# A change to a kernel

A Trainium2 kernel in Tile for eight cores. Each change is traced through the code before it is run; then its result is given, and at the end why.

## The inputs

From the reference program:

~~~python
D_MODEL = 1024
BATCH = 1
SEQ = 512
DEPTH = 1
EPS = 1e-6
POOL_WINDOWS = (2, 4, 8, 16)
POOL_GROUPS = 4
POOL_WIDTH = D_MODEL // 2
POOL_GROUP_DIM = POOL_WIDTH // POOL_GROUPS
DN_HEADS = 8
DN_HEAD_DIM = 128
DN_WIDTH = DN_HEADS * DN_HEAD_DIM
CONV_WIDTH = 4
CHUNK = 64
PEER_HEADS = 8
N_KEYS = 128
N_EXPERTS = N_KEYS * N_KEYS
PEER_TOPK = 16
PEER_HALF = 128
PEER_QUERY_DIM = 2 * PEER_HALF
PEER_BLOCK = 64
SPLIT_POINTS = (
    POOL_WIDTH,
    POOL_WIDTH + 3 * DN_WIDTH,
    POOL_WIDTH + 4 * DN_WIDTH,
    POOL_WIDTH + 4 * DN_WIDTH + DN_HEADS,
    POOL_WIDTH + 4 * DN_WIDTH + 2 * DN_HEADS,
    POOL_WIDTH + 4 * DN_WIDTH + 2 * DN_HEADS + D_MODEL,
)
IN_COLS = POOL_WIDTH + 4 * DN_WIDTH + 2 * DN_HEADS + 2 * D_MODEL
kernel_name = "hybrid_pool_deltanet_peer_block"
_drawn_inputs = setup_float32
def setup_float32(seed: int = 0) -> dict:
    key = jax.random.key(0)
    ks = jax.random.split(key, 20)
    f32 = jnp.float32
    def nrm(k, shape, scale):
        return scale * jax.random.normal(k, shape, f32)
    def gain(k, shape):
        return 1.0 + 0.05 * jax.random.normal(k, shape, f32)
    dt = jnp.exp(jax.random.uniform(ks[7], (DEPTH, DN_HEADS), f32, math.log(1e-3), math.log(1e-1)))
    dt_bias = dt + jnp.log(-jnp.expm1(-dt))
    a_log = jnp.log(jax.random.uniform(ks[8], (DEPTH, DN_HEADS), f32, 1.0, 16.0))
    return {
        "x": jax.random.normal(ks[0], (BATCH, SEQ, D_MODEL), f32),
        "mix_norm_w": gain(ks[1], (DEPTH, D_MODEL)),
        "w_in": nrm(ks[2], (DEPTH, D_MODEL, IN_COLS), D_MODEL ** -0.5),
        "pool_w": nrm(ks[3], (DEPTH, POOL_GROUPS, POOL_GROUP_DIM, POOL_GROUP_DIM), POOL_GROUP_DIM ** -0.5),
        "pool_scale": 1.0 + 0.1 * jax.random.normal(ks[4], (DEPTH, POOL_WIDTH), f32),
        "conv_w": nrm(ks[5], (DEPTH, CONV_WIDTH, 3 * DN_WIDTH), CONV_WIDTH ** -0.5),
        "a_log": a_log,
        "dt_bias": dt_bias,
        "dn_norm_w": gain(ks[6], (DEPTH, DN_HEAD_DIM)),
        "w_pool_up": nrm(ks[9], (DEPTH, POOL_WIDTH, D_MODEL), POOL_WIDTH ** -0.5),
        "w_dn_up": nrm(ks[10], (DEPTH, DN_WIDTH, D_MODEL), DN_WIDTH ** -0.5),
        "w_mix_out": nrm(ks[11], (DEPTH, D_MODEL, D_MODEL), D_MODEL ** -0.5),
        "ffn_norm_w": gain(ks[12], (DEPTH, D_MODEL)),
        "peer_w_query": nrm(ks[13], (DEPTH, D_MODEL, PEER_HEADS * PEER_QUERY_DIM), D_MODEL ** -0.5),
        "peer_keys_1": nrm(ks[14], (DEPTH, PEER_HEADS, N_KEYS, PEER_HALF), PEER_HALF ** -0.5),
        "peer_keys_2": nrm(ks[15], (DEPTH, PEER_HEADS, N_KEYS, PEER_HALF), PEER_HALF ** -0.5),
        "peer_down": nrm(ks[16], (DEPTH, N_EXPERTS, D_MODEL), D_MODEL ** -0.5),
        "peer_up": nrm(ks[17], (DEPTH, N_EXPERTS, D_MODEL), PEER_HEADS ** -0.5),
        "final_norm_w": gain(ks[18], (D_MODEL,)),
    }
def setup_float32(seed=0):
    import zlib
    import numpy as np
    out = dict(_drawn_inputs(seed))
    spreads = {}
    factors = {}
    for name, (base, spread) in spreads.items():
        noise = np.random.default_rng([zlib.crc32(name.encode()), seed]).standard_normal(out[name].shape)
        drawn = base * np.exp(spread * noise) if base else spread * noise
        out[name] = __import__('jax').numpy.asarray(drawn.astype(out[name].dtype))
    for name, factor in factors.items():
        out[name] = (out[name] * factor).astype(out[name].dtype)
    return out
def setup_inputs():
    return {k: jnp.asarray(v).astype(jnp.bfloat16) for k, v in setup_float32(0).items()}
~~~

## The kernel

This version passes the check below. Parts that the changes do not touch are left out, as marked.

~~~python
from collections import deque
import ml_dtypes
import numpy as np
import concourse.bass as bass
import concourse.tile as tile
from concourse import mybir
from concourse.kernels.custom_comms.mesh import tile_mesh_einops_device
F32 = mybir.dt.float32
BF = mybir.dt.bfloat16
U32 = mybir.dt.uint32
ALU = mybir.AluOpType
ACT = mybir.ActivationFunctionType
AX = mybir.AxisListType
ET = mybir.EngineType
NC = 8
GROUPS = [list(range(NC))]
T = 512
D = 1024
TO = T // NC
EPS = 1e-6
NEG = -3.0e38
RECTS = ((0, 1, 16), (1, 1, 8), (2, 2, 5), (4, 4, 3), (8, 8, 1))
NCAND = sum(n * m for _, n, m in RECTS)
LEVELS = (2, 4, 8, 16, 32, 64, 128)
def input_shard_spec():
    return {}
def const_tables():
    i = np.arange(128)
    def bd(b):
        return (i[:, None] // b == i[None, :] // b).astype(np.float32)
    cb = [bd(b) - bd(b // 2) for b in LEVELS]
    triu = (i[:, None] <= i[None, :]).astype(np.float32)
# ... lines 33 to 43 left out
    pt = pt.transpose(0, 2, 1, 3).reshape(NC * 128, 384)
    return (pt.astype(ml_dtypes.bfloat16), np.concatenate(cb, 1).astype(ml_dtypes.bfloat16),
            np.concatenate(cf, 1).astype(np.float32), sel.astype(ml_dtypes.bfloat16))
def kernel(tc: tile.TileContext, ins: dict, outs: list) -> None:
    with tc.manual_schedule(engines={ET.PE, ET.Activation, ET.DVE}):
        body(tc, ins, outs)
def body(tc, ins, outs):
    nc = tc.nc
    out = outs[0][0]
    pid = nc.partition_id()
    V, S, G, PE = nc.vector, nc.scalar, nc.gpsimd, nc.tensor
    act = S.activation
# ... lines 56 to 59 left out
    t_sel = nc.inline_tensor(c_sel, name="c_sel")
    x_d = ins["x"][0]
    w_in = ins["w_in"][0].rearrange("(k p) n -> p k n", p=128)
    with tc.tile_pool(name="cst", bufs=1) as cst, \
         tc.tile_pool(name="ps", bufs=5, space=bass.MemoryType.PSUM) as psp, \
         tc.tile_pool(name="ps2", bufs=3, space=bass.MemoryType.PSUM) as psq:
        def pst(shape=(128, 512), dt=F32):
            return psp.tile(list(shape), dt, name="ps", tag="ps")
        s2 = tc.tile_pool(name="s2", bufs=1, side="right")
        s2p = s2.__enter__()
        e1_cm = tc.tile_pool(name="e1", bufs=1, side="right")
        e1 = e1_cm.__enter__()
        sw = tc.tile_pool(name="sw", bufs=1, side="right")
        swp = sw.__enter__()
        ep_cm = tc.tile_pool(name="ep", bufs=1)
        ep = ep_cm.__enter__()
        ident = cst.tile([128, 128], BF, name="ident")
        ones_b = cst.tile([128, 512], BF, name="ones_b")
        ones_m = ones_b[:, 0:128]
        V.memset(ones_b[:], 1.0)
        rows = e1.tile([8, 128], BF, name="rows")
        rowc = e1.tile([12, 128], BF, name="rowc")
        rows2 = e1.tile([21, 128], BF, name="rows2")
        x_sb = e1.tile([128, 4, D], BF, name="x_sb", tag="x_sb")
        wh = {key: e1.tile([128, 8, n], BF, name="wh", tag=f"wh{key}")
              for key, n in (("K", 128), ("V", 128), ("Q", 128), ("Z", 128), ("0", 128), ("1", 128), ("P", 66))}
        adt = ep.tile([128, 2], BF, name="adt")
        S.dma_start(out=rows[:], in_=ins["mix_norm_w"][0].rearrange("(k p) -> k p", p=128))
        W2, WF, PSC, DNW = 0, 8, 16, 20
        for i in range(4):
            nc.sync.dma_start(out=x_sb[:, i, :], in_=x_d[i * 128:(i + 1) * 128, :])
        with tc.manual_schedule(engines={ET.Pool}):
            G.memset(ident[:], 1.0)
            G.affine_select(out=ident[:], in_=ident[:], compare_op=ALU.is_equal, fill=0.0,
                            base=0, pattern=[[-1, 128]], channel_multiplier=1)
            G.dma_start(out=adt[:, 0:1], in_=ins["a_log"][0:1, bass.ds(pid, 1)].partition_broadcast(128))
            G.dma_start(out=adt[:, 1:2], in_=ins["dt_bias"][0:1, bass.ds(pid, 1)].partition_broadcast(128))
            for j in range(3):
                G.dma_start(out=rowc[4 * j:4 * j + 4, :],
                            in_=ins["conv_w"][0][:, bass.ds(pid * 128 + 1024 * j, 128)])
            Pz = ep.tile([128, 7, 4, 64], F32, name="Pz")
            G.memset(Pz[:].rearrange("p a b c -> p (a b c)"), 0.0)
        S.preload_act_table_set("natural_log_exp_and_others")
        HB = 512
        def ldw(key, c, o=0, n=128):
            nc.sync.dma_start(out=wh[key][:, :, o:o + n], in_=w_in[:, :, bass.ds(c, n)])
        ldw("P", pid * 64, 0, 64)
        ldw("P", pid + HB + 4096, 64, 1)
        ldw("P", pid + HB + 4104, 65, 1)
        ldw("K", pid * 128 + HB + 1024)
        cf = ep.tile([128, 2, 128], F32, name="cf")
        nc.sync.dma_start(out=cf[:].rearrange("p a b -> p (a b)"), in_=t_f[:, :])
        triu_f, nu = cf[:, 0, :], cf[:, 1, :]
        ldw("Q", pid * 128 + HB)
        mk = ep.tile([128, 7, 128], BF, name="mk")
        nc.sync.dma_start(out=mk[:].rearrange("p a b -> p (a b)"), in_=t_mk[:, :])
        ldw("V", pid * 128 + HB + 2048)
        ldw("Z", pid * 128 + HB + 3072)
        for j in range(2):
            ldw(str(j), pid * 128 + HB + 4112 + 1024 * j)
        ptab = ep.tile([128, 3, 128], BF, name="ptab")
        nc.sync.dma_start(out=ptab[:].rearrange("p a b -> p (a b)"), in_=t_pt[bass.ds(pid * 128, 128), :])
        G.dma_start(out=rows2[W2:W2 + 8, :], in_=ins["ffn_norm_w"][0].rearrange("(k p) -> k p", p=128))
        G.dma_start(out=rows2[WF:WF + 8, :], in_=ins["final_norm_w"].rearrange("(k p) -> k p", p=128))
        G.dma_start(out=rows2[PSC:PSC + 4, :], in_=ins["pool_scale"][0].rearrange("(k p) -> k p", p=128))
        G.dma_start(out=rows2[DNW:DNW + 1, :], in_=ins["dn_norm_w"][0:1, :])
        downT = cst.tile([128, 8, 16, 128], BF, name="downT")
        hT = cst.tile([128, 8, TO], F32, name="hT")
        x2 = cst.tile([128, 8, 8, TO], BF, name="x2")
        xn2 = cst.tile([128, 8, TO], BF, name="xn2")
        eps_t = cst.tile([128, 1], F32, name="eps_t")
        epq = cst.tile([128, 1], F32, name="epq")
        e16 = cst.tile([128, 1], F32, name="e16")
        wq = cst.tile([128, 8, 256], BF, name="wq")
        keysT = cst.tile([128, 2, 128], BF, name="keysT")
        sel = cst.tile([128, TO], BF, name="sel")
# ... lines 136 to 138 left out
        TT = [ep.tile([128, 384], BF, name=f"TT{n}") for n in range(4)]
        Tm = [t_[:, 0:128] for t_ in TT]
        Tt = [t_[:, 128:256] for t_ in TT]
        dnup = swp.tile([128, 8, D], BF, name="dnup")
        plup = swp.tile([128, 4, D], BF, name="plup")
        plw = swp.tile([64, 8, 128], BF, name="plw")
        mixw = swp.tile([128, 8, D], BF, name="mixw")
        xo = s2p.tile([TO, D], BF, name="xo")
        kst = s2p.tile([128, 2, 128], BF, name="kst")
        dn_d = ins["peer_down"][0].rearrange("(a b) d -> a b d", b=128)
        dsts = {}
        def load_dn(q4, ap):
            nc.sync.dma_start(out=ap, in_=dn_d[:, bass.ds(pid * 16 + q4, 1), :].rearrange("a b d -> a (b d)"))
            dsts[q4] = ap
        def load_early():
            nc.sync.dma_start(out=dnup[:], in_=ins["w_dn_up"][0].rearrange("(k p) n -> p k n", p=128))
            nc.sync.dma_start(out=mixw[:], in_=ins["w_mix_out"][0].rearrange("(k p) n -> p k n", p=128))
            xa = e1.tile([128, 4, D], BF, name="xa", tag="x_sb")
            for q4 in range(4):
                load_dn(q4, xa[:, q4, :])
            nc.sync.dma_start(out=wq[:], in_=ins["peer_w_query"][0].rearrange("(k p) n -> p k n", p=128)[:, :, bass.ds(pid * 256, 256)])
        def load_wh():
            for q4, key in enumerate("KQVZ01"):
                t_ = e1.tile([128, 8, 128], BF, name="xw", tag=f"wh{key}")
                load_dn(4 + q4, t_[:].rearrange("p k c -> p (k c)"))
        nc.sync.dma_start(out=plup[:], in_=ins["w_pool_up"][0].rearrange("(k p) n -> p k n", p=128))
        nc.sync.dma_start(out=plw[:], in_=ins["pool_w"][0].rearrange("g (h p) d -> p (g h) d", p=64))
        nc.sync.dma_start(out=xo[:], in_=x_d[bass.ds(pid * TO, TO), :])
        nc.sync.dma_start(out=kst[:, 0:1, :], in_=ins["peer_keys_1"][0].rearrange("h k c -> k h c")[:, bass.ds(pid, 1), :])
        nc.sync.dma_start(out=kst[:, 1:2, :], in_=ins["peer_keys_2"][0].rearrange("h k c -> k h c")[:, bass.ds(pid, 1), :])
        nc.sync.dma_start(out=sel[:], in_=t_sel[bass.ds(pid * 128, 128), :])
        pend = deque()
        nxt_unit = [0]
        def bg(n, engs="VA", pool="q", lag=1):
            for u in range(n):
# ... lines 174 to 177 left out
                if pool == "q":
                    p = psq.tile([128, 4, 128], BF, name="psd", tag="psd")
                else:
                    p = pst([128, 4, 128], BF)
                for k in range(4):
                    kk = 4 * hh + k
                    PE.transpose(p[:, k, :], dst[:, kk * 128:(kk + 1) * 128], ident[:])
                def evac(e, p=p, q4=q4, hh=hh):
                    (V.tensor_copy if e == "V" else S.copy)(downT[:, 4 * hh:4 * hh + 4, q4, :], p[:])
                pend.append((evac, engs[nxt_unit[0] % len(engs)]))
                nxt_unit[0] += 1
                while len(pend) > lag:
                    f, e = pend.popleft()
                    f(e)
        def bg_flush():
            while pend:
                f, e = pend.popleft()
                f(e)
        def warm(n):
            for _ in range(n):
                p = psq.tile([128, 512], F32, name="psd", tag="psd")
                PE.matmul(p[:], ones_m, ones_b[:], start=True, stop=True)
        vecs = e1.tile([128, 8], F32, name="vecs")
        vecc = e1.tile([128, 12], F32, name="vecc")
        vec2 = cst.tile([128, 21], F32, name="vec2")
        ss1 = e1.tile([128, 4], F32, name="ss1")
        rs1 = e1.tile([128, 4], F32, name="rs1")
        mh = ep.tile([128, 4], F32, name="mh")
        V.memset(mh[:], -0.5)
        xT = e1.tile([128, 8, T], BF, name="xT")
        pre = e1.tile([128, 3, T + 4], BF, name="pre")
        V.memset(pre[:, :, 0:4], 0.0)
        bin1 = ep.tile([128, 8, 3, TO], BF, name="bin1")
        bout1 = s2p.tile([128, 8, 3, TO], BF, name="bout1")
        V.memset(bin1[64:128, :, 2, :], 0.0)
        def ssq(i, a):
            junk = e1.tile([128, D], BF, name="junk", tag="scr", bufs=2)
            if a:
                act(junk[:], x_sb[:, i, :], ACT.Square, accum_out=ss1[:, i:i + 1])
            else:
                V.scalar_tensor_tensor(junk[:], x_sb[:, i, :], 1.0, x_sb[:, i, :], ALU.mult, ALU.mult,
                                       accum_out=ss1[:, i:i + 1])
        xb = {}
        def xtr(i):
            half, i2 = divmod(i, 2)
            for kk in range(2):
                if i2 == 0:
                    xb[half, kk] = pst([128, 4, 256], BF)
                for k in range(4):
                    PE.transpose(xb[half, kk][:, k, i2 * 128:(i2 + 1) * 128],
                                 x_sb[:, i, (4 * kk + k) * 128:(4 * kk + k + 1) * 128], ident[:])
        def xevac(half, engs="VAVAVAVA"):
            for e, kx in zip(engs, (0, 4, 1, 5, 2, 6, 3, 7)):
                dst = xT[:, kx, half * 256:(half + 1) * 256]
                src = xb[half, kx // 4][:, kx % 4, :]
                if e == "V":
                    V.tensor_scalar(dst, src, vecs[:, kx:kx + 1], None, ALU.mult)
                else:
                    act(dst, src, ACT.Copy, scale=vecs[:, kx:kx + 1])
        def rows_t(src, n, dst):
            p = psq.tile([128, n], BF, name="psd", tag="psd")
            PE.transpose(p[:], src[:], ident[:n, :n])
            V.tensor_copy(dst[:], p[:])
        warm(4)
        xtr(0)
        for n in range(4):
            V.tensor_copy(TT[n][:, 0:256].rearrange("p (a c) -> p a c", a=2), ident[:].unsqueeze(1).to_broadcast([128, 2, 128]))
        ssq(0, False)
        ssq(1, True)
        warm(1)
        rows_t(rows, 8, vecs)
        xtr(1)
        xevac(0)
        warm(1)
        xtr(2)
        warm(1)
        xtr(3)
        xevac(1, "VAVAVAVV")
        ssq(2, False)
        ssq(3, True)
        rows_t(rowc, 12, vecc)
        act(rs1[:], ss1[:], ACT.Ln, scale=1.0 / D, bias=eps_t[:])
        act(rs1[:], rs1[:], ACT.Exp, scale=-0.5)
        diag = e1.tile([128, 12, 128], BF, name="diag")
        def build_diag(j, eng):
            eng.tensor_tensor(diag[:, 4 * j:4 * j + 4, :], ident[:].unsqueeze(1).to_broadcast([128, 4, 128]),
                              vecc[:, 4 * j:4 * j + 4].unsqueeze(2).to_broadcast([128, 4, 128]), ALU.mult)
        build_diag(1, G)
        build_diag(0, G)
        build_diag(2, G)
        load_early()
        bag = {}
        pba = pst([128, 4, 66])
        def pba_mm(n):
            for k in range(8):
                PE.matmul(pba[:, n, :], xT[:, k, n * 128:(n + 1) * 128], wh["P"][:, k, :], start=k == 0, stop=k == 7)
        def proj_items(key, wkey, pool=None):
            def one(k):
                if k == 0:
                    bag[key] = pst([128, T]) if pool else psq.tile([128, T], F32, name="psd", tag="psd")
                PE.matmul(bag[key][:], wh[wkey][:, k, :], xT[:, k, :], start=k == 0, stop=k == 7)
            return [lambda k=k: one(k) for k in range(8)]
        def conv_items(key, j, pool=None):
            def one(t):
                if t == 0:
                    bag[key] = pst([128, T]) if pool else psq.tile([128, T], F32, name="psd", tag="psd")
                PE.matmul(bag[key][:], diag[:, 4 * j + t, :], pre[:, j, 1 + t:1 + t + T], start=t == 0, stop=t == 3)
            return [lambda t=t: one(t) for t in range(4)]
        def run(fs):
            for f in fs:
                f()
        warm(2)
        pba_mm(0)
        pba_mm(1)
        warm(2)
        pba_mm(2)
        pba_mm(3)
        adf = ep.tile([128, 2], F32, name="adf")
        ba = ep.tile([128, 4, 2], F32, name="ba")
        plT = ep.tile([128, 4, 64], BF, name="plT")
        beta = ep.tile([128, 4], F32, name="beta")
        al = ep.tile([128, 4], F32, name="al")
        ab = ep.tile([128, 4], F32, name="ab")
        gg = ep.tile([128, 4], F32, name="gg")
        ea = ep.tile([128, 1], F32, name="ea")
        rs1b = e1.tile([128, 4, 128], BF, name="rs1b")
        rs1c = e1.tile([128, 4, 128], BF, name="rs1c")
        rs1e = e1.tile([128, 4], F32, name="rs1e")
        V.tensor_copy(rs1b[:], rs1[:].unsqueeze(2).to_broadcast([128, 4, 128]))
        V.tensor_tensor(rs1e[:], rs1[:], rs1b[:, :, 0], ALU.subtract)
        V.tensor_copy(rs1c[:], rs1e[:].unsqueeze(2).to_broadcast([128, 4, 128]))
        V.tensor_copy(adf[:], adt[:])
        V.tensor_tensor(ba[:], pba[:, :, 64:66], rs1[:].unsqueeze(2).to_broadcast([128, 4, 2]), ALU.mult)
        V.tensor_scalar(al[:], ba[:, :, 1], adf[:, 1:2], None, ALU.add)
        V.scalar_tensor_tensor(ab[:], al[:], -1.0, al[:], ALU.mult, ALU.min)
        run(proj_items("k", "K", 1))
# ... lines 314 to 320 left out
        rsb = e1.tile([128, T], F32, name="rsb")
        act(rsb[:], prs[:], ACT.Copy)
        act(ea[:], adf[:, 0:1], ACT.Exp)
        act(ab[:], ab[:], ACT.Exp)
# ... lines 325 to 327 left out
        def evac_pre(j, p):
            V.tensor_tensor(pre[:, j, 4:], p[:], rsb[:], ALU.mult)
        def f2(name):
            return ep.tile([128, T], F32, name=name, tag="f2", bufs=4)
        def tanh_half(p):
            th = f2("th")
            act(th[:], p[:], ACT.Tanh, scale=0.5)
            return th
        QT = ep.tile([128, T], BF, name="QT")
        KT = ep.tile([128, T], BF, name="KT")
        VT = ep.tile([128, T], BF, name="VT")
        evac_pre(1, bag["k"])
        V.scalar_tensor_tensor(gg[:], al[:], 0.0, ab[:], ALU.max, ALU.add)
        V.tensor_scalar(gg[:], gg[:], ea[:], -1.0, ALU.mult, ALU.mult)
        gbc = f2("gbc")
        V.tensor_copy(gbc[:].rearrange("p (n c) -> p n c", n=4), gg[:].unsqueeze(2).to_broadcast([128, 4, 128]))
        V.tensor_tensor(plT[:], pba[:, :, 0:64], rs1[:].unsqueeze(2).to_broadcast([128, 4, 64]), ALU.mult)
        V.tensor_scalar(beta[:], beta[:], 1.0, None, ALU.add)
        V.reciprocal(beta[:], beta[:])
        run(conv_items("ck", 1, 1))
# ... lines 348 to 351 left out
        pgc = psq.tile([128, 4], F32, name="psd", tag="psd")
# ... lines 353 to 356 left out
        ngc = ep.tile([128, 4], F32, name="ngc")
# ... lines 358 to 360 left out
        Eb = ep.tile([128, T], BF, name="Eb")
        for n in range(4):
            c = slice(n * 128, (n + 1) * 128)
            V.scalar_tensor_tensor(Eu[:, c], pgb[:, c], ngc[:, n:n + 1], nu, ALU.add, ALU.min)
        V.scalar_tensor_tensor(KT[:], thk[:], 1.0, pck[:], ALU.add, ALU.mult)
        act(Eb[:], Eu[:], ACT.Exp)
        egc = ep.tile([128, T], BF, name="egc")
        glast = ep.tile([128, 4], F32, name="glast")
        sqk = ep.tile([128, T], BF, name="sqk", tag="sq", bufs=2)
        act(sqk[:], KT[:], ACT.Square)
        pkk = pst()
        for n in range(4):
            c = slice(n * 128, (n + 1) * 128)
            PE.matmul(pkk[:, c], KT[:, c], KT[:, c], start=True, stop=True)
        run(vi[4:8])
# ... lines 376 to 378 left out
        def m4(a):
            return a.unsqueeze(1).to_broadcast([128, 4, 128])
        def v4(a):
            return a.rearrange("p (n c) -> p n c", c=128)
        Lt = ep.tile([128, T], BF, name="Lt")
        Lof = ep.tile([128, 7, T], BF, name="Lof")
        V.tensor_tensor(Lt[:], pkk[:], Eb[:], ALU.mult)
        ksum = ep.tile([128, 4], F32, name="ksum")
        r2k = ep.tile([128, 4], F32, name="r2k")
        nb2 = ep.tile([128, 4], F32, name="nb2")
        rk = ep.tile([128, 4], F32, name="rk")
        vsc = ep.tile([128, 4], F32, name="vsc")
        def lof(eng, li):
            eng.tensor_tensor(v4(Lof[:, li, :]), v4(Lt[:]), m4(mk[:, li, :]), ALU.mult)
# ... lines 393 to 395 left out
        act(egc[:], pgb[:], ACT.Exp)
        V.tensor_scalar(ksum[:], pks[:], 4.0 * EPS, None, ALU.add)
        V.reciprocal(r2k[:], ksum[:])
        V.scalar_tensor_tensor(nb2[:], r2k[:], -1.0, beta[:], ALU.mult, ALU.mult)
        V.tensor_copy(glast[:], pgb[:].rearrange("p (n c) -> p n c", c=128)[:, :, 127])
        G.tensor_tensor(rk[:], ksum[:], mh[:], ALU.pow)
        work = deque()
        def pe_item(f):
            work.append((True, f))
        def x_item(f):
            work.append((False, f))
        def fill(n):
            while work and (n > 0 or not work[0][0]):
                is_pe, f = work.popleft()
                f()
                n -= is_pe
        Pb = Pz[:].rearrange("p a b c -> p (a b c)").bitcast(BF).rearrange("p (a b c) -> p a b c", a=7, b=4)
        bank = {}
        def half(a, par, w):
            return a.rearrange("p (g two w) -> p g two w", two=2, w=w)[:, :, par, :]
        def both(n, w):
            a = TT[n][:, 0:2 * (128 + w)].rearrange("p (a c) -> p a c", a=2)[:, :, 0:128]
            return a.rearrange("p a (g two w) -> p a g two w", two=2, w=w)[:, :, :, 0, :]
        def first(li, pair):
            w, last = LEVELS[li] // 2, li == len(LEVELS) - 1
            for n in pair:
                bank[n] = pst([128, 256])
                PE.matmul(bank[n][:, 0:64], Lof[:, li, n * 128:(n + 1) * 128], half(Tm[n], 0, w), start=True, stop=True)
            for n in pair:
                dst = half(Pb[:, li, n, :], 0, w)
                src = bank[n][:, 0:64].rearrange("p (g w) -> p g w", w=w)
                if n < 2:
                    V.tensor_scalar(dst, src, nb2[:, n:n + 1], None, ALU.mult)
                else:
                    act(dst, src, ACT.Copy, scale=nb2[:, n:n + 1])
        def second(li, pair):
            w, last = LEVELS[li] // 2, li == len(LEVELS) - 1
            for n in pair:
                Pn = Pb[:, li, n, :]
                o = [bank[n][:, 128 + 64 * x:192 + 64 * x] for x in range(2)]
                for x in range(1 if last else 0, 2):
                    if n >= 2:
                        PE.matmul(o[x], ident[:], half((Tm, Tt)[x][n], x, w), start=True, stop=False)
                    if x == 0:
                        PE.matmul(o[0], Tt[n], half(Pn, 0, w), start=n < 2, stop=True)
                    else:
                        PE.matmul(o[1], Pn, half(Tt[n], 1, w), start=n < 2, stop=True)
            for n in pair:
                if last:
                    dst = half(Tt[n], 1, w)
                    src = bank[n][:, 192:256].rearrange("p (g w) -> p g w", w=w)
                else:
                    dst = both(n, w)
                    src = bank[n][:, 128:256].rearrange("p (a g w) -> p a g w", a=2, w=w)
                if n < 2:
                    V.tensor_tensor(dst, src, dst, ALU.add)
                else:
                    act(dst, src, ACT.Copy)
        QD = ep.tile([128, T], BF, name="QD")
        At = ep.tile([128, T], BF, name="At")
        Kd = ep.tile([128, T], BF, name="Kd")
        Kb = ep.tile([128, T], BF, name="Kb")
        Vb = ep.tile([128, T], BF, name="Vb")
        kd = ep.tile([128, 4], F32, name="kd")
        be = ep.tile([128, 4], F32, name="be")
        egl = ep.tile([128, 4], F32, name="egl")
        sqq = ep.tile([128, T], BF, name="sqq", tag="sq", bufs=2)
        zz = ep.tile([128, T], BF, name="zz")
        og = ep.tile([128, T], BF, name="og")
        xoT = s2p.tile([128, 8, TO], BF, name="xoT")
        def f_small():
            act(be[:], ngc[:], ACT.Exp, scale=-1.0)
            act(egl[:], glast[:], ACT.Exp)
            V.tensor_tensor(be[:], be[:], nb2[:], ALU.mult)
            V.tensor_tensor(kd[:], glast[:], ngc[:], ALU.add)
            act(kd[:], kd[:], ACT.Exp)
        def psq_tr(key, src, dt=BF):
            bag[key] = p = psq.tile([128, T], dt, name="psd", tag="psd")
            for n in range(4):
                c = slice(n * 128, (n + 1) * 128)
                PE.transpose(p[:, c], src[:, c], ident[:])
        def f_q3():
            V.scalar_tensor_tensor(QT[:], bag["thq"][:], 1.0, bag["q2"][:], ALU.add, ALU.mult)
            G.tensor_tensor(QD[:], QT[:], egc[:], ALU.mult)
            G.tensor_scalar(sqq[:], QT[:], 128.0 * 128.0 * EPS, 0.0, ALU.mult, ALU.add)
            G.tensor_tensor(sqq[:], sqq[:], QT[:], ALU.mult)
        def f_v3():
            V.scalar_tensor_tensor(VT[:], bag["thv"][:], 1.0, bag["cv"][:], ALU.add, ALU.mult)
            V.scalar_tensor_tensor(vsc[:], rk[:], 0.5, beta[:], ALU.mult, ALU.mult)
        def f_vt2(n):
            c = slice(n * 128, (n + 1) * 128)
            act(Vb[:, c], bag["vt"][:, c], ACT.Copy, scale=vsc[:, n:n + 1])
        def f_kt2(n):
            c = slice(n * 128, (n + 1) * 128)
            if n:
                act(Kb[:, c], bag["kt"][:, c], ACT.Copy, scale=be[:, n:n + 1])
            if n < 3:
                act(Kd[:, c], bag["kt"][:, c], ACT.Copy, scale=kd[:, n:n + 1])
        def f_at():
            bag["at"] = p = psq.tile([128, T], F32, name="psd", tag="psd")
            for n in range(4):
                c = slice(n * 128, (n + 1) * 128)
                PE.matmul(p[:, c], KT[:, c], QT[:, c], start=True, stop=True)
        def f_at2():
            V.tensor_tensor(At[:], bag["at"][:], Eb[:], ALU.mult)
        def f_vecs():
            p = psq.tile([128, 21], BF, name="psd", tag="psd")
            PE.transpose(p[:], rows2[:], ident[:21, :21])
            V.tensor_copy(vec2[:], p[:])
            V.tensor_scalar(vec2[:, DNW:DNW + 1], vec2[:, DNW:DNW + 1], 0.5, None, ALU.mult)
        def raw(key):
            t_ = f2("f2t")
            V.tensor_tensor(t_[:], bag[key][:], rsb[:], ALU.mult)
            bag[key + "f"] = t_
        def f_gate(j):
            act(bin1[:, :, j, :], bag[f"g{j}f"][:].rearrange("p (s t) -> p s t", s=8), ACT.Tanh, scale=0.5)
        def f_pool():
            bag["pool"] = p = psq.tile([64, T], F32, name="psd", tag="psd")
            for n in range(4):
                c = slice(n * 128, (n + 1) * 128)
                PE.matmul(p[:, c], plT[:, n, :], ptab[:, min(n, 1), :], start=True, stop=n == 0)
                if n:
                    PE.matmul(p[:, c], plT[:, n - 1, :], ptab[:, 2, :], start=False, stop=True)
        def f_xo():
            pxo = psq.tile([128, 8, TO], BF, name="psd", tag="psd")
            for k in range(8):
                PE.transpose(pxo[:, k, :], xo[:, k * 128:(k + 1) * 128], ident[:TO, :TO])
            V.tensor_copy(xoT[:], pxo[:])
        def f_keys():
            pkt = psq.tile([128, 2, 128], BF, name="psd", tag="psd")
            for half_ in range(2):
                PE.transpose(pkt[:, half_, :], kst[:, half_, :], ident[:])
            S.copy(keysT[:], pkt[:])
        def seq(pes, xs):
            xs = dict(xs)
            for i, f in enumerate(pes):
                pe_item(f)
                if i in xs:
                    x_item(xs[i])
        def later(f, *a):
            return lambda: f(*a)
        work.extend((True, f) for f in [lambda: psq_tr("kt", KT)])
        x_item(f_small)
        seq(conv_items("q2", 0), {1: later(f_kt2, 0), 2: later(f_kt2, 1)})
        x_item(lambda: bag.update(thq=tanh_half(bag["q2"])))
        x_item(lambda: evac_pre(2, bag["v"]))
        seq(proj_items("z", "Z"), {0: later(f_kt2, 2), 2: f_q3, 3: later(f_kt2, 3)})
        seq(conv_items("cv", 2), {})
        x_item(lambda: bag.update(thv=tanh_half(bag["cv"])))
        x_item(later(raw, "z"))
        pe_item(f_at)
        pe_item(f_pool)
        x_item(f_v3)
        x_item(lambda: bag.update(thz=tanh_half_s(bag["zf"])))
        pe_item(lambda: psq_tr("vt", VT))
        x_item(lambda: S.copy(bin1[0:64, :, 2, :], bag["pool"][:].rearrange("p (s t) -> p s t", s=8)))
        x_item(f_at2)
        pe_item(f_vecs)
        for n in range(4):
            x_item(later(f_vt2, n))
        x_item(lambda: V.scalar_tensor_tensor(zz[:], bag["thz"][:], 1.0, bag["zf"][:], ALU.add, ALU.mult))
        seq(proj_items("g0", "0"), {})
        seq(proj_items("g1", "1"), {1: later(raw, "g0"), 2: later(f_gate, 0)})
        x_item(later(raw, "g1"))
        x_item(later(f_gate, 1))
        pe_item(f_xo)
        pe_item(f_keys)
        def tanh_half_s(t_):
            th = f2("thz")
            act(th[:], t_[:], ACT.Tanh, scale=0.5)
            return th
        PA, PB = (0, 2), (1, 3)
        for li in range(len(LEVELS)):
# ... lines 569 to 573 left out
            if li == 0:
                evac_pre(0, bag["q"])
            fill(2 if li else 1)
            second(li, PA)
            first(li, PB)
            fill(2)
        second(len(LEVELS) - 1, PB)
        Wt = [None] * 4
        for n in range(1, 4):
            c = slice(n * 128, (n + 1) * 128)
            pw = pst([128, 128])
            PE.matmul(pw[:], Kb[:, c], Tt[n], start=True, stop=True)
            t_ = ep.tile([128, 128], BF, name="Wt", tag=f"Wt{n}")
            act(t_[:], pw[:], ACT.Copy)
            Wt[n] = t_
        St = ep.tile([128, 128], F32, name="St")
        Sb = None
        oS = ep.tile([128, 3 * 128], F32, name="oS")
        osq = ep.tile([128, T], BF, name="osq", tag="sq2", bufs=1)
        rob = ep.tile([128, T], BF, name="rob", tag="sq3", bufs=1)
        def pv_start(n):
            p = pst([128, 128])
            PE.matmul(p[:], Tt[n], Vb[:, n * 128:(n + 1) * 128], start=True, stop=n == 0)
            return p
        def onorm(c, po, part):
            if part == 0:
                bag["pn"] = pn = psq.tile([128, T], F32, name="psd", tag="psd")
                PE.matmul(pn[:, c], ones_m, sqq[:, c], start=True, stop=False)
                PE.matmul(pn[:, c], ones_m, osq[:, c], start=False, stop=True)
                return
            ro = f2("ro")
            act(ro[:, c], bag["pn"][:, c], ACT.Ln, scale=1.0 / 128, bias=epq[:])
            act(rob[:, c], ro[:, c], ACT.Exp, scale=-0.5)
            V.scalar_tensor_tensor(rob[:, c], rob[:, c], vec2[:, DNW:DNW + 1], zz[:, c], ALU.mult, ALU.mult)
            V.tensor_tensor(og[:, c], po, rob[:, c], ALU.mult)
        def left():
            return len([1 for w_ in work if w_[0]])
        while work and (left() > 14 or not work[0][0]):
            fill(1)
        pvn = pv_start(0)
        for n in range(4):
            c = slice(n * 128, (n + 1) * 128)
            po = pst([128, 128])
            if n:
                PE.matmul(pvn[:], Wt[n][:], Sb[:], start=False, stop=True)
                PE.matmul(po[:], Sb[:], QD[:, c], start=True, stop=False)
            vn = ep.tile([128, 128], BF, name="vn", tag="vn", bufs=2)
            V.tensor_copy(vn[:], pvn[:])
            if n < 3:
                pvn = pv_start(n + 1)
            if n == 3:
                onorm(slice(0, 384), oS[:], 0)
            else:
                fill(2)
            if n < 3:
                pkv = pst([128, 128])
                PE.matmul(pkv[:], Kd[:, c], vn[:], start=True, stop=True)
            PE.matmul(po[:], vn[:], At[:, c], start=n == 0, stop=True)
            if n < 3:
                Sn = ep.tile([128, 128], BF, name="Sb", tag="Sb2", bufs=2)
                if n == 0:
                    V.tensor_copy(Sn[:], pkv[:])
                    S.copy(St[:], pkv[:])
                else:
                    V.scalar_tensor_tensor(Sn[:], St[:], egl[:, n:n + 1], pkv[:], ALU.mult, ALU.add)
                    V.scalar_tensor_tensor(St[:], St[:], egl[:, n:n + 1], pkv[:], ALU.mult, ALU.add)
                Sb = Sn
                act(osq[:, c], po[:], ACT.Square)
                act(oS[:, c], po[:], ACT.Copy)
                fill(100 if n == 2 else 4)
                if n == 2:
                    S.preload_act_table_set("natural_log_exp_and_others")
                    tile_mesh_einops_device(tc, bout1[:].rearrange("p s j t -> p s (j t)"),
                                            bin1[:].rearrange("p s j t -> p (s j t)"),
                                            rearrange="R p (S c) -> S p R c", replica_groups=GROUPS)
        onorm(slice(0, 384), oS[:], 1)
        act(osq[:, 384:], po[:], ACT.Square)
        load_wh()
        onorm(slice(384, 512), po[:], 0)
        ypT = s2p.tile([128, 4, TO], BF, name="ypT")
        pyp = pst([128, 4, TO])
        for g in range(4):
            for h in range(2):
                PE.matmul(pyp[:, g, :], plw[:, 2 * g + h, :], bout1[0:64, 2 * g + h, 2, :], start=h == 0, stop=h == 1)
        onorm(slice(384, 512), po[:], 1)
        V.tensor_tensor(ypT[:], pyp[:], vec2[:, PSC:PSC + 4].unsqueeze(2).to_broadcast([128, 4, TO]), ALU.mult)
        oT = s2p.tile([128, 8, TO], BF, name="oT")
        tile_mesh_einops_device(tc, oT[:], og[:], rearrange="R p (S c) -> S p R c", replica_groups=GROUPS)
        ep_cm.__exit__(None, None, None)
        late_cm = tc.tile_pool(name="late", bufs=1, reuse_waits="tile")
        lp = late_cm.__enter__()
        aT = lp.tile([128, 16, 4, 8, TO // 4], BF, name="aT")
        grs = [lp.tile([128, 8, 16, TO // 4], BF, name=f"gr{i}") for i in range(4)]
        def h4(a, h):
            return a[:, 4 * h:4 * h + 4]
        for q4 in range(10, 16):
            ap = grs[(q4 - 10) // 2][:].rearrange("p r j t -> p (r j t)")[:, (q4 % 2) * D:(q4 % 2) * D + D]
# ... lines 671 to 676 left out
        ya = s2p.tile([128, 8, TO], F32, name="ya", tag="sf", bufs=2)
        V.scalar_tensor_tensor(ya[:], bout1[:, :, 0, :], 1.0, pya[:], ALU.add, ALU.mult)
        yb = s2p.tile([128, 8, TO], F32, name="yb", tag="sf", bufs=2)
        mg = s2p.tile([128, 8, TO], BF, name="mg")
        for h in range(2):
            pyb = pst([128, 4, TO])
            for m in range(4 * h, 4 * h + 4):
                for k in range(8):
                    PE.matmul(pyb[:, m - 4 * h, :], dnup[:, k, m * 128:(m + 1) * 128], oT[:, k, :], start=k == 0, stop=k == 7)
            V.scalar_tensor_tensor(h4(yb, h), h4(bout1, h)[:, :, 1, :], 1.0, pyb[:], ALU.add, ALU.mult)
            V.tensor_tensor(h4(mg, h), h4(yb, h), h4(ya, h), ALU.add)
        hsq = s2p.tile([128, 8, TO], BF, name="hsq")
        hw = s2p.tile([128, 8, TO], F32, name="hw", tag="sf", bufs=2)
        for h in range(2):
            ph = pst([128, 4, TO])
            for m in range(4 * h, 4 * h + 4):
                for k in range(8):
                    PE.matmul(ph[:, m - 4 * h, :], mixw[:, k, m * 128:(m + 1) * 128], mg[:, k, :], start=k == 0, stop=k == 7)
            V.scalar_tensor_tensor(h4(hT, h), ph[:], 0.5, h4(xoT, h), ALU.mult, ALU.add)
            act(h4(hsq, h), h4(hT, h), ACT.Square)
            V.tensor_tensor(h4(hw, h), h4(hT, h), vec2[:, W2 + 4 * h:W2 + 4 * h + 4].unsqueeze(2).to_broadcast([128, 4, TO]), ALU.mult)
        bg(2, "AV", "p")
        pss = pst([128, TO])
        for k in range(8):
            PE.matmul(pss[:], ones_m, hsq[:, k, :], start=k == 0, stop=k == 7)
        r2 = s2p.tile([128, TO], F32, name="r2")
# ... lines 703 to 710 left out
        rt_cm = tc.tile_pool(name="rt", bufs=1, reuse_waits="tile")
        lt = rt_cm.__enter__()
        up_d = ins["peer_up"][0].rearrange("(a b) d -> a b d", b=128)
        iok = lt.tile([128, 128], U32, name="iok")
        G.iota(iok[:], pattern=[[1, 128]], base=0, channel_multiplier=0)
        iorep = lt.tile([128, 128, 16], BF, name="iorep")
        G.iota(iorep[:], pattern=[[1, 128], [0, 16]], base=0, channel_multiplier=0, allow_small_or_imprecise_dtypes=True)
        qT = lt.tile([128, 2, T], BF, name="qT")
        for half in range(2):
# ... lines 720 to 723 left out
            if half:
                V.tensor_copy(qT[:, half, :], src)
            else:
                S.copy(qT[:, half, :], src)
        NP = 4
        PT = TO // NP
        dj = [0]
        def down(n=1):
            for _ in range(n):
                j = dj[0]
                if j >= 16:
                    return
                dj[0] += 1
                p = pst([128, 8, TO])
                for k in range(8):
                    PE.matmul(p[:], downT[:, k, j, :], x2[:, :, k, :], start=k == 0, stop=k == 7)
                act(aT[:, j].rearrange("p n r t -> p r n t"), p[:].rearrange("p r (n t) -> p r n t", n=NP), ACT.Gelu)
# ... lines 741 to 743 left out
        ub_cm = tc.tile_pool(name="ub", bufs=1, side="right", reuse_waits="tile")
        ub = ub_cm.__enter__()
        upw = ub.tile([128, 16, D], BF, name="upw")
        for q4 in range(4):
            V.memset(upw[0:1, 4 * q4, 0:2], 0.0)
            nc.sync.dma_start(out=upw[:, 4 * q4:4 * q4 + 4, :], in_=up_d[:, bass.ds(pid * 16 + 4 * q4, 4), :])
        down()
        psc = [pst([128, 4, 128]), pst([128, 4, 128])]
# ... lines 752 to 754 left out
        s_emb = lt.tile([128, 2, 4, 128], U32, name="s_emb")
# ... lines 756 to 758 left out
        v16 = lt.tile([128, 2, 4, 16], F32, name="v16")
        tmp = lt.tile([128, 2, 4, 128], F32, name="tmp")
# ... lines 761 to 768 left out
        ib = lt.tile([128, 2, 4, 16], U32, name="ib")
        vm = lt.tile([128, 2, 4, 16], F32, name="vm")
# ... lines 771 to 776 left out
        cand = lt.tile([128, 4, NCAND], F32, name="cand")
        cidx = lt.tile([128, 4, NCAND], U32, name="cidx")
        off = 0
        for k0, n, m in RECTS:
            def rect(a):
                return a[:, :, off:off + n * m].rearrange("p h (a b) -> p h a b", b=m)
            def fst(a):
                return a[:, 0, :, k0:k0 + n].unsqueeze(3).to_broadcast([128, 4, n, m])
            def snd(a):
                return a[:, 1, :, 0:m].unsqueeze(2).to_broadcast([128, 4, n, m])
# ... lines 787 to 791 left out
        w16 = lt.tile([128, 4, 16], F32, name="w16")
# ... lines 793 to 799 left out
        scu = lt.tile([128, 4, 16], U32, name="scu")
        V.tensor_scalar(scu[:], wu, 0xFFFFC000, 0, ALU.bitwise_and, ALU.bitwise_or)
        ii = lt.tile([128, 2, 4, 16], U32, name="ii")
        V.tensor_scalar(ii[:, 0], wu, 7, 127, ALU.logical_shift_right, ALU.bitwise_and)
        V.tensor_scalar(ii[:, 1], wu, 127, 0, ALU.bitwise_and, ALU.bitwise_or)
        r3 = lt.tile([128, 3, 4, 16], BF, name="r3")
        V.tensor_copy(r3[:, 0:2], ii[:])
        ex = lt.tile([128, 4, 16], F32, name="ex")
        zs = lt.tile([128, 4], F32, name="zs")
# ... lines 809 to 814 left out
        r3d = lt.tile([128, 8, 3, 16], BF, name="r3d")
        for b in range(2):
            V.tensor_copy(r3d[:, b::2], r3[:].rearrange("p a n k -> p n a k"))
        land = lt.tile([128, 8, 3, 16], BF, name="land")
# ... lines 819 to 821 left out
        landc = lt.tile([128, 3, 8, 16], BF, name="landc")
# ... lines 823 to 826 left out
        rT = lt.tile([128, 3, TO], BF, name="rT")
        V.tensor_copy(rT[:], p3[:])
        gr = []
        def mulA(pc, js):
            for j in js:
                V.tensor_tensor(aT[:, j, pc], aT[:, j, pc], gr[pc][:, :, j, :], ALU.mult)
        hots = {}
        def onehots(pc):
            ts = slice(pc * PT, (pc + 1) * PT)
            o1 = lt.tile([128, 128, PT], BF, name="o1", tag="o1", bufs=2)
            o2 = lt.tile([128, 128, PT], BF, name="o2", tag="o2", bufs=2)
            def bc(a):
                return rT[:, a, ts].unsqueeze(1).to_broadcast([128, 128, PT])
            V.tensor_tensor(o1[:], iorep[:], bc(0), ALU.is_equal)
            V.tensor_tensor(o2[:], iorep[:], bc(1), ALU.is_equal)
            V.tensor_tensor(o2[:], o2[:], bc(2), ALU.mult)
            hots[pc] = (o1, o2)
        def gate_piece(pc):
            o1, o2 = hots[pc]
            gs = lt.tile([128, 128, PT], BF, name="gs", tag="gs", bufs=2)
            for t0 in range(0, PT, 4):
                p = psq.tile([128, 4, 128], F32, name="psd", tag="psd")
                for t in range(4):
                    PE.matmul(p[:, t, :], o1[:, :, t0 + t], o2[:, :, t0 + t], start=True, stop=True)
                S.copy(gs[:, :, t0:t0 + 4].rearrange("p i t -> p t i"), p[:])
            tile_mesh_einops_device(tc, grs[pc][:].rearrange("p r j t -> p r (j t)"),
                                    gs[:].rearrange("p i t -> p (i t)"),
                                    rearrange="R p (S c) -> S p R c", replica_groups=GROUPS)
            gr.append(grs[pc])
# ... lines 856 to 877 left out
        l2_cm = tc.tile_pool(name="l2", bufs=1, reuse_waits="tile")
        l2 = l2_cm.__enter__()
        hf = l2.tile([128, 8, TO], F32, name="hf")
        hfw = l2.tile([128, 8, TO], F32, name="hfw")
        class Part:
            pass
        def part_new(p0, p1, tag, gs):
            q = Part()
            q.p0, q.p1, q.n, q.tp = p0, p1, p1 - p0, (p1 - p0) * PT
            q.t = slice(p0 * PT, p1 * PT)
            q.gs = gs
            q.ys = [l2.tile([128, 8, gs, q.tp], BF, name=f"ys{tag}{g}") for g in range(8 // gs)]
            q.yr = [l2.tile([128, 8, gs, q.tp], BF, name=f"yr{tag}{g}") for g in range(8 // gs)]
            q.tag = tag
            return q
        def up(q, m):
            p = pst([128, q.n, 8, PT])
            for j in range(16):
                PE.matmul(p[:], upw[:, j, m * 128:(m + 1) * 128], aT[:, j, q.p0:q.p1], start=j == 0, stop=j == 15)
            src = p[:].rearrange("p n r t -> p r n t")
            dst = q.ys[m // q.gs][:, :, m % q.gs, :].rearrange("p r (n t) -> p r n t", n=q.n)
            if m % 2:
                V.tensor_copy(dst, src)
            else:
                S.copy(dst, src)
        def send(q, g):
            tile_mesh_einops_device(tc, q.yr[g][:].rearrange("p r m t -> p r (m t)"),
                                    q.ys[g][:].rearrange("p s m t -> p (s m t)"),
                                    rearrange="R p (S c) -> S p R c", replica_groups=GROUPS)
        def reduce(q, g):
            gs = q.gs
            p = pst([128, gs, q.tp])
            for r in range(8):
                PE.matmul(p[:], ident[:], q.yr[g][:, r], start=r == 0, stop=r == 7)
            ms = slice(gs * g, gs * g + gs)
            V.tensor_tensor(hf[:, ms, q.t], p[:], hT[:, ms, q.t], ALU.add)
            if g == 0:
                q.fsq = l2.tile([128, 8, q.tp], BF, name=f"fsq{q.tag}")
            act(q.fsq[:, ms], hf[:, ms, q.t], ACT.Square)
            V.tensor_tensor(hfw[:, ms, q.t], hf[:, ms, q.t],
                            vec2[:, WF + gs * g:WF + gs * g + gs].unsqueeze(2).to_broadcast([128, gs, q.tp]), ALU.mult)
        def norm(q):
            pf = pst([128, q.tp])
            for k in range(8):
                PE.matmul(pf[:], ones_m, q.fsq[:, k, :], start=k == 0, stop=k == 7)
            rf = l2.tile([128, q.tp], F32, name=f"rf{q.tag}")
            act(rf[:], pf[:], ACT.Ln, scale=1.0 / D, bias=eps_t[:])
            act(rf[:], rf[:], ACT.Exp, scale=-0.5)
            q.of = l2.tile([128, 8, q.tp], BF, name=f"of{q.tag}")
            V.tensor_tensor(q.of[:], hfw[:, :, q.t], rf[:].unsqueeze(1).to_broadcast([128, 8, q.tp]), ALU.mult)
        def finish_part(q):
            pof = [pst([q.tp, 4, 128], BF) for _ in range(2)]
            for k in range(8):
                PE.transpose(pof[k // 4][:, k % 4, :], q.of[:, k, :], ident[:])
            oo = l2.tile([q.tp, D], BF, name=f"oo{q.tag}")
            V.tensor_copy(oo[:, 0:512], pof[0][:].rearrange("p k d -> p (k d)"))
            S.copy(oo[:, 512:], pof[1][:].rearrange("p k d -> p (k d)"))
            q.oall = oall = l2.tile([q.tp, 8, D], BF, name=f"oall{q.tag}")
            tile_mesh_einops_device(tc, oall[:], oo[:], repeat="R p c -> S p R c", replica_groups=GROUPS)
        def store(q, eng):
            eng.dma_start(out=out.rearrange("(r p) d -> p r d", p=TO)[q.t], in_=q.oall[:])
        A = part_new(0, 3, "a", 4)
        B = part_new(3, 4, "b", 8)
# ... lines 941 to 971 left out
~~~

## The check

Each version is built for the chip and then run in the instruction-level simulator with its race detector on. The run must end, and the outputs must be finite and agree with the reference within bounds. A version can fail by a data race, a semaphore race, a deadlock, NaN or inf, wrong values, a read of memory that it has not written, or a refusal by the build. The simulator fills memory that was never written with NaN and refuses most reads of bytes that still belong to an earlier tile. Tile gives a tile its slot at its first write; tiles of one tag take their slots in the order in which the code first writes them, while other ready work may be reordered; a deadlock over slots is found when the kernel is built.

## Change 1, to the kernel above

~~~diff
--- before.py
+++ after.py
@@ -85,6 +85,8 @@
               for key, n in (("K", 128), ("V", 128), ("Q", 128), ("Z", 128), ("0", 128), ("1", 128), ("P", 66))}
         adt = ep.tile([128, 2], BF, name="adt")
         S.dma_start(out=rows[:], in_=ins["mix_norm_w"][0].rearrange("(k p) -> k p", p=128))
+        for j in range(3):
+            S.dma_start(out=rowc[4 * j:4 * j + 4, :], in_=ins["conv_w"][0][:, bass.ds(pid * 128 + 1024 * j, 128)])
         W2, WF, PSC, DNW = 0, 8, 16, 20
         for i in range(4):
             nc.sync.dma_start(out=x_sb[:, i, :], in_=x_d[i * 128:(i + 1) * 128, :])
@@ -94,9 +96,6 @@
                             base=0, pattern=[[-1, 128]], channel_multiplier=1)
             G.dma_start(out=adt[:, 0:1], in_=ins["a_log"][0:1, bass.ds(pid, 1)].partition_broadcast(128))
             G.dma_start(out=adt[:, 1:2], in_=ins["dt_bias"][0:1, bass.ds(pid, 1)].partition_broadcast(128))
-            for j in range(3):
-                G.dma_start(out=rowc[4 * j:4 * j + 4, :],
-                            in_=ins["conv_w"][0][:, bass.ds(pid * 128 + 1024 * j, 128)])
             Pz = ep.tile([128, 7, 4, 64], F32, name="Pz")
             G.memset(Pz[:].rearrange("p a b c -> p (a b c)"), 0.0)
         S.preload_act_table_set("natural_log_exp_and_others")
@@ -250,21 +249,16 @@
         xevac(0)
         warm(1)
         xtr(2)
-        warm(1)
         xtr(3)
         xevac(1, "VAVAVAVV")
         ssq(2, False)
         ssq(3, True)
-        rows_t(rowc, 12, vecc)
         act(rs1[:], ss1[:], ACT.Ln, scale=1.0 / D, bias=eps_t[:])
         act(rs1[:], rs1[:], ACT.Exp, scale=-0.5)
         diag = e1.tile([128, 12, 128], BF, name="diag")
         def build_diag(j, eng):
             eng.tensor_tensor(diag[:, 4 * j:4 * j + 4, :], ident[:].unsqueeze(1).to_broadcast([128, 4, 128]),
                               vecc[:, 4 * j:4 * j + 4].unsqueeze(2).to_broadcast([128, 4, 128]), ALU.mult)
-        build_diag(1, G)
-        build_diag(0, G)
-        build_diag(2, G)
         load_early()
         bag = {}
         pba = pst([128, 4, 66])
@@ -286,10 +280,10 @@
         def run(fs):
             for f in fs:
                 f()
-        warm(2)
+        warm(3)
         pba_mm(0)
         pba_mm(1)
-        warm(2)
+        warm(4)
         pba_mm(2)
         pba_mm(3)
         adf = ep.tile([128, 2], F32, name="adf")
@@ -306,6 +300,10 @@
         V.tensor_copy(rs1b[:], rs1[:].unsqueeze(2).to_broadcast([128, 4, 128]))
         V.tensor_tensor(rs1e[:], rs1[:], rs1b[:, :, 0], ALU.subtract)
         V.tensor_copy(rs1c[:], rs1e[:].unsqueeze(2).to_broadcast([128, 4, 128]))
+        rows_t(rowc, 12, vecc)
+        build_diag(1, G)
+        build_diag(0, G)
+        build_diag(2, G)
         V.tensor_copy(adf[:], adt[:])
         V.tensor_tensor(ba[:], pba[:, :, 64:66], rs1[:].unsqueeze(2).to_broadcast([128, 4, 2]), ALU.mult)
         V.tensor_scalar(al[:], ba[:, :, 1], adf[:, 1:2], None, ALU.add)
@@ -554,6 +552,7 @@
         for n in range(4):
             x_item(later(f_vt2, n))
         x_item(lambda: V.scalar_tensor_tensor(zz[:], bag["thz"][:], 1.0, bag["zf"][:], ALU.add, ALU.mult))
+        x_item(lambda: G.tensor_scalar(zz[:], zz[:], vec2[:, DNW:DNW + 1], 0.0, ALU.mult, ALU.add))
         seq(proj_items("g0", "0"), {})
         seq(proj_items("g1", "1"), {1: later(raw, "g0"), 2: later(f_gate, 0)})
         x_item(later(raw, "g1"))
@@ -576,7 +575,7 @@
             fill(2 if li else 1)
             second(li, PA)
             first(li, PB)
-            fill(2)
+            fill(1)
         second(len(LEVELS) - 1, PB)
         Wt = [None] * 4
         for n in range(1, 4):
@@ -588,14 +587,16 @@
             Wt[n] = t_
         St = ep.tile([128, 128], F32, name="St")
         Sb = None
-        oS = ep.tile([128, 3 * 128], F32, name="oS")
+        oS = ep.tile([128, T], F32, name="oS")
         osq = ep.tile([128, T], BF, name="osq", tag="sq2", bufs=1)
         rob = ep.tile([128, T], BF, name="rob", tag="sq3", bufs=1)
         def pv_start(n):
             p = pst([128, 128])
             PE.matmul(p[:], Tt[n], Vb[:, n * 128:(n + 1) * 128], start=True, stop=n == 0)
             return p
-        def onorm(c, po, part):
+        def left():
+            return len([1 for w_ in work if w_[0]])
+        def onorm(c, part):
             if part == 0:
                 bag["pn"] = pn = psq.tile([128, T], F32, name="psd", tag="psd")
                 PE.matmul(pn[:, c], ones_m, sqq[:, c], start=True, stop=False)
@@ -604,12 +605,12 @@
             ro = f2("ro")
             act(ro[:, c], bag["pn"][:, c], ACT.Ln, scale=1.0 / 128, bias=epq[:])
             act(rob[:, c], ro[:, c], ACT.Exp, scale=-0.5)
-            V.scalar_tensor_tensor(rob[:, c], rob[:, c], vec2[:, DNW:DNW + 1], zz[:, c], ALU.mult, ALU.mult)
-            V.tensor_tensor(og[:, c], po, rob[:, c], ALU.mult)
+            V.tensor_tensor(og[:, c], oS[:, c], rob[:, c], ALU.mult)
         def left():
             return len([1 for w_ in work if w_[0]])
-        while work and (left() > 14 or not work[0][0]):
+        while left() > 18:
             fill(1)
+        fill(0)
         pvn = pv_start(0)
         for n in range(4):
             c = slice(n * 128, (n + 1) * 128)
@@ -621,10 +622,9 @@
             V.tensor_copy(vn[:], pvn[:])
             if n < 3:
                 pvn = pv_start(n + 1)
+            fill(2)
             if n == 3:
-                onorm(slice(0, 384), oS[:], 0)
-            else:
-                fill(2)
+                onorm(slice(0, 384), 0)
             if n < 3:
                 pkv = pst([128, 128])
                 PE.matmul(pkv[:], Kd[:, c], vn[:], start=True, stop=True)
@@ -639,23 +639,24 @@
                     V.scalar_tensor_tensor(St[:], St[:], egl[:, n:n + 1], pkv[:], ALU.mult, ALU.add)
                 Sb = Sn
                 act(osq[:, c], po[:], ACT.Square)
-                act(oS[:, c], po[:], ACT.Copy)
-                fill(100 if n == 2 else 4)
-                if n == 2:
+                V.tensor_tensor(oS[:, c], po[:], zz[:, c], ALU.mult)
+                fill((3, 100, 0)[n])
+                if n == 1:
                     S.preload_act_table_set("natural_log_exp_and_others")
                     tile_mesh_einops_device(tc, bout1[:].rearrange("p s j t -> p s (j t)"),
                                             bin1[:].rearrange("p s j t -> p (s j t)"),
                                             rearrange="R p (S c) -> S p R c", replica_groups=GROUPS)
-        onorm(slice(0, 384), oS[:], 1)
         act(osq[:, 384:], po[:], ACT.Square)
+        V.tensor_tensor(oS[:, 384:], po[:], zz[:, 384:], ALU.mult)
+        onorm(slice(0, 384), 1)
         load_wh()
-        onorm(slice(384, 512), po[:], 0)
+        onorm(slice(384, 512), 0)
+        onorm(slice(384, 512), 1)
         ypT = s2p.tile([128, 4, TO], BF, name="ypT")
         pyp = pst([128, 4, TO])
         for g in range(4):
             for h in range(2):
                 PE.matmul(pyp[:, g, :], plw[:, 2 * g + h, :], bout1[0:64, 2 * g + h, 2, :], start=h == 0, stop=h == 1)
-        onorm(slice(384, 512), po[:], 1)
         V.tensor_tensor(ypT[:], pyp[:], vec2[:, PSC:PSC + 4].unsqueeze(2).to_broadcast([128, 4, TO]), ALU.mult)
         oT = s2p.tile([128, 8, TO], BF, name="oT")
         tile_mesh_einops_device(tc, oT[:], og[:], rearrange="R p (S c) -> S p R c", replica_groups=GROUPS)
~~~

### Trace

1. Hunks in order.
 - The three `rowc` loads move from `G.dma_start` in the Pool block to `S.dma_start`.
 - One `warm(1)` goes. `rows_t(rowc, 12, vecc)` and the `build_diag` calls move after `rs1c`. `warm(2)`, `warm(2)` become `warm(3)`, `warm(4)` (psq tag `psd`).
 - A new work item scales `zz` in place on G by `vec2[:, DNW]`.
 - The level loop's last `fill(2)` becomes `fill(1)`.
 - `oS` grows from 384 to 512 columns; `onorm` loses `po`; `left` gets a second copy above it.
 - The drain becomes `while left() > 18: fill(1)`, then `fill(0)`.
 - `fill(2)` now runs for every n, followed at n=3 by `onorm(..., 0)`.
 - `oS` receives `po * zz` on V; the fills become `(3, 100, 0)[n]`; the preload and first exchange move from n=2 to n=1.
 - The tail gains `oS[:, 384:]` and reorders the `onorm` calls.

2. `rowc` load. Each trip writes partitions 0-3, 4-7, 8-11 with 128 bf16 columns from `pid * 128 + 1024 * j`; the last column reached is 7*128+2048+127 = 3071 of 3072. Can ScalarE's queue issue it? It is a plain copy without cast or transpose, and the Trainium skill's DMA page gives plain DMAs to SP or ACT. The same `pid` expression feeds sync and G DMAs; the printed lines show it on no S DMA, a small remaining doubt about the register, though expressions are lowered per engine. `rowc` is declared above the new line, so the bytes are written under that name before `PE.transpose` reads them.

3. Moved transpose and `diag`. The new order is `rs1c` write, `rows_t` (PE into a psq tile, V into `vecc`), then three G multiplies, each writing four `diag` blocks. Is `diag` or `vecc` read sooner? The printed reader is `conv_items`, first run as `run(conv_items("ck", 1, 1))`, much later. `build_diag(1, G)` precedes it, and 0 and 2 precede the queued `q2` and `cv`. `diag`'s tile and the function stay above. G's operands `ident`, `vecc` and `diag` are all SBUF, so the no-PSUM rule holds.

4. psq slots at that place. Three slots: `warm` tiles have one writer and no reader, so each frees after its matmul. The `rowc` tile frees after `V.tensor_copy`. On DVE that copy follows `rs1c`, which needs only `rs1`, from ACT. `pba` in psp stays held until `plT`, but `bag["k"]` takes another of five psp slots; `xb`'s four were released by `xevac` copies issued earlier. Lines 314 to 320 are not visible, but they follow as before. The removed `warm(1)` wrote nothing anyone reads.

5. Counting the work queue. PE items: kt 1, q2 4, z 8, cv 4, at 1, pool 1, vt 1, vecs 1, g0 8, g1 8, xo 1, keys 1: 39 in all. Behind `f_vecs` lie 8+8+1+1 = 18. Printed level fills take (1 + 6*2) + 7*1 = 20, leaving 19 if the omitted lines 569 to 573 pop none. Then `fill(1)` pops `f_vecs`, n becomes 0, and the non-PE items follow: four `f_vt2`, the V write of `zz`, the G scaling. If more had been popped, the loop is skipped, and `fill(0)` still drains non-PE items at the head. So is every input of the recurrence written?
 - `Kb`: `f_kt2(3)` follows z item 3, PE pop 1+4+4 = 9, below 20, so the `Wt` matmuls see it.
 - `Vb`, `At`, `QD`: all queued ahead of g0, so before `pv_start(0)`.

6. `zz` scaling. `f_vecs` writes `vec2` and halves `DNW` as an earlier item; then V writes `zz`, then G reads and writes `zz`. Might V read `zz` unscaled? The first read, `V.tensor_tensor(oS[:, c], po[:], zz[:, c], ...)` at n=0, is traced after step 5's drain, and Tile turns that RAW edge on G into a semaphore wait. G's operand is bf16 SBUF with a [128,1] fp32 SBUF scalar and immediate 0.0. The reverse edge, G waiting on V's `vec2` and `zz`, points at earlier DVE instructions only, so no cycle arises between the queues. The neighbouring G work from `f_q3` uses other tiles.

7. Values. Before: `rob * DNW * zz * po`. After: `oS = po * (zz * DNW)` in fp32, then `og = oS * rob`. The product is equal apart from where bf16 rounding falls. `osq` still squares the raw `po`, so the norm does not see `zz`.

8. Recurrence by hand.
 - n=0: `fill(2)`, `oS[0:128]`, `fill(3)`: up to five of 18 gone.
 - n=1: `fill(2)`, then `fill(100)` empties the queue including `f_gate(1)`, `f_xo`, `f_keys`; then preload and exchange.
 - n=2: `fill(2)` and `fill(0)` find nothing. At n=3 `fill(2)` likewise, then `onorm(slice(0,384), 0)` reads `osq` parts already written for n=0..2.
 
 Does the exchange at n=1 send unfinished `bin1`? Planes 0 and 1 come from `f_gate`, plane 2 from the pool copy plus the early memset of partitions 64-127; all are traced before it. `bout1` has its own s2p slot and no earlier writer in the printed code. After the preload only Square, Copy, Ln and Exp are printed before Gelu; every Tanh was drained beforehand.

9. Slots in the loop. psp per trip: `pvn`, `po`, the next `pvn`, `pkv`, four of five, each with its readers issued in that trip or the next. `po` of n=3 is read by Square and the new V multiply, so it frees before `pyp`; formerly it lasted longer. psq ends with g0, g1, xo, keys, then `pn`; their evacuations are traced before `pn` at n=3. The f2 ring is thq, thv, zf, thz, g0f, g1f, ro, ro: the first `ro` reuses zf, whose last reader is the V write of `zz`, and the second reuses thz, same reader. Nothing waits on a later instruction.

10. Tail. `onorm(slice(0,384), 1)` reads the first `pn` before `onorm(slice(384,512), 0)` rebinds `bag["pn"]` to a new tile. That tile's columns 384-511 get start=True then an accumulate, and part 1 reads just these. `oS[:, 384:]` is 128 columns, the shape of `po`, written before the last `og`. All four `onorm` calls match the two-argument signature; the duplicate `left` is harmless. `load_wh` still follows every g and z projection. `oS` grows 512 bytes per partition, too little to sum with declarations unseen.

11. Weighing. No place leads to a fault; remaining doubts are the `pid` offset on ACT's queue, the 512 bytes and G's scalar operand form. The riskiest new access is the G in-place write of `zz` against V's reads, closed by `fill(0)` ahead of `pv_start(0)` together with Tile's dependency. The forecast is a pass.

Verdict before the run: it passes the check (chance of passing: 87 in 100).

### Result

The version passed the check.

## Why change 1 passed

A near version read memory that it had not written, or went out of bounds:

~~~text
concourse.bass_interp.WorkerFailure: Worker process crashed during simulation: 1 (exit code 1), 2 (exit code 1), 3 (exit code 1), 4 (exit code 1), 5 (exit code 1), 6 (exit code 1), 7 (exit code 1), 8 (exit code 1)
Worker 1 raised RuntimeError: Attempt to read data for sbuf tensor Vb_494 (id: 94) accessed memory that's uninitialized
(The other workers' errors are in this exception's `raised`, and on stderr.)
~~~

From that version to this one:

~~~diff
--- before.py
+++ after.py
@@ -595,4 +595,6 @@
             PE.matmul(p[:], Tt[n], Vb[:, n * 128:(n + 1) * 128], start=True, stop=n == 0)
             return p
+        def left():
+            return len([1 for w_ in work if w_[0]])
         def onorm(c, part):
             if part == 0:
@@ -607,4 +609,7 @@
         def left():
             return len([1 for w_ in work if w_[0]])
+        while left() > 18:
+            fill(1)
+        fill(0)
         pvn = pv_start(0)
         for n in range(4):
~~~

The easiest place to break was `pv_start(0)`, which reads `Vb` through `PE.matmul(p[:], Tt[n], Vb[:, n * 128:(n + 1) * 128], ...)`. `Vb` is written only by the four queued `f_vt2` items, and these stand behind `f_vecs` in `work`.

The queue holds 39 PE items. The printed level fills pop 1 + 6*2 + 7*1 = 20, the last being `psq_tr("vt", VT)`. That leaves 19 with `f_vecs` at the head. `while left() > 18:` is therefore true once. Its `fill(1)` pops `f_vecs` and then, because `fill` continues while the head is not a PE item, all four `f_vt2` items and both `zz` items.

The near version goes straight from the `onorm` and `left` definitions to `pvn = pv_start(0)`. Its message names `Vb_494` as uninitialized, which is that matmul's operand. The rule comes from the code and the message: an item that still sits in `work` has issued nothing, so Tile has no write to order the read behind, and the simulator refuses the read.

On a chip. No chip run of this version is shown, and a pass in the simulator leaves that open.

The trace in hindsight. The forecast was right. Step 5 decided it: 39 items, 20 popped, 19 left, so the loop runs `f_vecs` and the `f_vt2` items before `Vb` is read.

Step 11 is false in "closed by `fill(0)` ahead of `pv_start(0)`". With 19 left, `fill(1)` inside the loop does that work. `fill(0)` then meets the first g0 item at the head and pops nothing. Step 5's fallback, that `fill(0)` "still drains non-PE items at the head" if more had been popped, is empty for the same reason: every `fill` returns only with a PE item at the head or with `work` empty. The `zz` read would also follow trip 0's `fill(2)`; the access that needed the drain was `Vb`.

Step 5 assumed that the left-out lines 569 to 573 pop no PE item. The near message agrees: one more pop would have written `Vb`. Step 4 leaned on unseen lines 314 to 320. The pass settles the `pid` offset on ACT's queue, the 512 bytes and G's scalar operand for build and simulator.

To carry over. When a change lowers the fills that drain a deferred work queue, recount the pops up to each direct read and check that the items writing its operand, here `f_vt2` for `Vb`, have been popped by then.
